# A change to a kernel

A Trainium2 kernel in raw Bass. Each change is traced through the code before it is run; then its result is given, and at the end why.

## The inputs

From the reference program:

~~~python
D_MODEL = 1024
BATCH = 1
SEQ = 512
DEPTH = 2
GRID_W = 64
CTX_LEN = 256
N_MIXERS = 2
NORM_EPS = 1e-6
MLA_HEADS = 8
QK_NOPE = 128
QK_ROPE = 64
V_DIM = 128
Q_LORA = 256
KV_LORA = 128
MLA_WIDTH = MLA_HEADS * V_DIM
MLA_IN_WIDTH = Q_LORA + KV_LORA + QK_ROPE + MLA_WIDTH
ROPE_AXIS_DIM = QK_ROPE // 2
ROPE_THETA = 10000.0
Q_BLOCK = 128
FOURIER_WIDTH = D_MODEL
FOURIER_GROUPS = 8
FOURIER_GROUP_DIM = FOURIER_WIDTH // FOURIER_GROUPS
N_MLA_LAYERS = (DEPTH + 1) // 2
N_FOURIER_LAYERS = DEPTH // 2
ADA_STD = 0.5 * D_MODEL ** -0.5
DEPTH_2 = 1
MOBA_HEADS = 8
MOBA_HEAD_DIM = 64
MOBA_BLOCK = 256
MOBA_TOPK = 3
MOBA_Q_CHUNK = 32
GLA_HEADS = 4
GLA_DK = D_MODEL // 2 // GLA_HEADS
GLA_DV = D_MODEL // GLA_HEADS
GLA_GATE_RANK = 16
GLA_GATE_TAU = 16.0
GLA_CHUNK = 64
T5_BUCKETS = 32
T5_MAX_DIST = 128
D_FF = 4 * D_MODEL
EPS = 1e-6
MOBA_WIDTH = MOBA_HEADS * MOBA_HEAD_DIM
GLA_K_WIDTH = GLA_HEADS * GLA_DK
GLA_V_WIDTH = GLA_HEADS * GLA_DV
D_IN = sum(IN_SPLIT_SIZES)
def setup_inputs(seed=0):
    out = dict(first_inputs(seed))
    for name, value in second_inputs(seed + 1).items():
        if name != "x":
            out[name + "_2"] = value
    return out
def setup_inputs(seed=0):
    import zlib
    import numpy as np
    out = dict(_drawn_inputs(seed))
    spreads = {}
    factors = {'ctx': 7.263,
     'norm_g': 8.0,
     'b_ada': 3.451,
     'mla_g_qa': 8.0,
     'mla_g_kva': 8.0,
     'moba_q_norm_g_2': 8.0,
     'moba_k_norm_g_2': 8.0,
     'gla_gate_bias_2': 4.037,
     'gla_out_norm_g_2': 3.493,
     't5_bias_2': 3.232}
    for name, (base, spread) in spreads.items():
        noise = np.random.default_rng([zlib.crc32(name.encode()), seed]).standard_normal(out[name].shape)
        drawn = base * np.exp(spread * noise) if base else spread * noise
        out[name] = jnp.asarray(drawn.astype(out[name].dtype))
    for name, factor in factors.items():
        out[name] = (out[name] * factor).astype(out[name].dtype)
    return out
~~~

## The kernel

This version passes the check below. Parts that the changes do not touch are left out, as marked.

~~~python
import math
from contextlib import ExitStack
import numpy as np
import concourse.bass as bass
from concourse import mybir
P = 128
T = 512
TC = 256
TK = T + TC
D = 1024
KC = D // P
TT = T // P
# ... lines 13 to 16 left out
ROPE = 64
# ... lines 18 to 22 left out
HALF = T // 2
MH = 8
MD = 64
# ... lines 26 to 35 left out
A0, G1, HD, MO, FG, FZ, FO, MV, MK, MS, BM, GK, GG, BG, WO, FF = (
# ... lines 37 to 64 left out
    norm = 1.0 / math.sqrt(T * GROUP)
# ... lines 66 to 92 left out
def build(nc, d):
# ... lines 94 to 98 left out
    with ctx:
# ... lines 100 to 105 left out
        HT = at("residual", 0, [P, KC, T])
        UH = at("u_hi", 16, [P, KC, T], f32r)
        UL = at("u_lo", 32, [P, KC, T], f32r)
        RAW = at("w_raw", 48, [P, 2, KC * P])
        WH = at("w_hi", 56, [P, 4, KC * P], f32r)
        WL = at("w_lo", 72, [P, 4, KC * P], f32r)
        YH = at("y_hi", 88, [P, KC, T], f32r)
        YL = at("y_lo", 104, [P, KC, T], f32r)
        SG = at("gated", 120, [P, KC, T])
# ... lines 115 to 119 left out
        ONES = at("ones", 153, [P, P])
        COLS = at("cols", 153.5, [P, P])
        ADAL = [at(f"ada_lat{n}", 154 + 0.125 * n, [P, 24]) for n in range(2)]
        ADAC = at("ada_ctx", 154.25, [P, 16])
        MULL = [at(f"mul_lat{n}", 154.375 + 0.0625 * n, [P, KC]) for n in range(2)]
# ... lines 125 to 128 left out
        NMAX = at("neg_max", 154.75, [P, 4])
        PSUM_ = at("prob_sum", 154.8125, [P, 4])
        EPST = at("eps", 154.875, [P, 1])
# ... lines 132 to 134 left out
        RS = at("rstd", 156, [P, T])
        ACC = at("sq_sum", 158, [P, T])
        SQ = at("squares", 160, [P, 2, T])
        E = at("stage", 164, [P, 2, T])
        UCH = at("uc_hi", 88, [P, KC, TC], f32r)
        UCL = at("uc_lo", 96, [P, KC, TC], f32r)
# ... lines 141 to 143 left out
        XTOK = at("x_tok", 104, [P, TT, D])
# ... lines 145 to 148 left out
        JUNK = at("junk", 170, [P, D])
        CTOK = at("ctx_tok", 174, [P, TC // P, D])
# ... lines 151 to 173 left out
        DFH, DFL = at("dft_tok_hi", 168, [P, 8, HALF], f32r), at("dft_tok_lo", 176, [P, 8, HALF], f32r)
# ... lines 175 to 179 left out
        DFR = at("dft_tok_raw", 136, [P, 8, HALF])
# ... lines 181 to 206 left out
        AMH, AML = at("attn_hi", 201, [P, T], f32r), at("attn_lo", 203, [P, T], f32r)
        AMF = at("attn", 205, [P, T])
        EB, EN = at("exp_decay", 156, [P, T]), at("exp_growth", 158, [P, T])
        GVH, GVL = at("gv_hi", 88, [P, TT, T], f32r), at("gv_lo", 104, [P, TT, T], f32r)
        QDH = [at("qdec_hi0", 112, [P, T], f32r), at("qdec_hi1", 168, [P, T], f32r)]
        QDL = [at("qdec_lo0", 114, [P, T], f32r), at("qdec_lo1", 172, [P, T], f32r)]
        DEC = at("chunk_decay", 154.6875, [P, 2, NCH])
        GSIG = at("gate_gla_sb", 168, [P, KC, T])
        KIH, KIL = at("kinv_hi", 116, [P, T], f32r), at("kinv_lo", 118, [P, T], f32r)
# ... lines 216 to 221 stand in the diff
            return ap.bitcast(f32)
        raw_full = [sem(f"raw_full{s}") for s in range(2)]
        hi_done = sem("w_hi_done")
        lo_done = sem("w_lo_done")
        tile_done = sem("tile_done")
        s_vec = sem("vec_loaded")
        s_x = sem("x_loaded")
        s_ctx = sem("ctx_loaded")
        s_const = sem("const_loaded")
        mo_half = sem("attention_out_first_half")
# ... lines 232 to 261 left out
        norm = {k: sem(f"norm_{k}") for k in ("h", "sq", "acc", "ss", "sqrt", "rstd", "e", "hi", "lo")}
        HALVES = (slice(0, HALF), slice(HALF, T))
        N0 = 4 + 2 * 4
        def so_far(n, k):
            if n == 0:
                return 0
            first = {"acc": N0 + 2, "h": N0, "sq": N0, "ss": 2, "sqrt": 2, "rstd": 2}.get(k, 2 * KC)
            return first + {"acc": KC + 2, "ss": 1, "sqrt": 1, "rstd": 1}.get(k, KC) * (n - 1)
# ... lines 270 to 474 left out
        def _(pool):
            def split_lo(t0, i, j, per=4):
                pool.wait_ge(hi_done, tile_no(t0 + 1, i, j, per))
                pool.tensor_tensor(WL[:, j, :], RAW[:, j % 2, :], f(WH[:, j, :]), ALU.subtract).then_inc(lo_done, 1)
            def clear_sum(n):
                pool.memset(ACC[:, 0:T // 2], 0.0).then_inc(norm["acc"], 1)
                pool.memset(ACC[:, T // 2:T], 0.0).then_inc(norm["acc"], 1)
                pool.wait_ge(norm["acc"], so_far(n, "acc") + 2)
            def add_square(n, c, slot):
                pool.wait_ge(norm["sq"], so_far(n, "sq") + c + 1)
                pool.wait_ge(norm["acc"], so_far(n, "acc") + c + 2)
                pool.tensor_tensor(ACC[:], ACC[:], SQ[:, slot, :], ALU.add).then_inc(norm["acc"], 1)
# ... lines 487 to 493 left out
            def head_lo(h):
                pool.wait_ge(hi_done, HD + h + 1)
                pool.tensor_tensor(WL[:, h % 4, 0:768], RAW[:, h % 2, 0:768], f(WH[:, h % 4, 0:768]), ALU.subtract).then_inc(lo_done, 1)
# ... lines 497 to 501 left out
            def add_half_square(n, cols):
                pool.wait_ge(norm["sq"], n + 1)
                pool.wait_ge(norm["acc"], n + 2)
                pool.tensor_tensor(ACC[:, cols], ACC[:, cols], SQ[:, n % 2, cols], ALU.add).then_inc(norm["acc"], 1)
# ... lines 506 to 521 left out
            pool.wait_ge(norm["rstd"], 2)
# ... lines 523 to 525 left out
            with pool.Fori(0, 2) as i:
                for j in range(4):
# ... lines 528 to 530 left out
                    pool.tensor_tensor(ACC2[:], ACC2[:], E[:, j % 2, :], ALU.add).then_inc(s2_acc, 1)
# ... lines 532 to 568 left out
        def _(act):
            def split_hi(t0, i, j, per=4):
                act.wait_ge(raw_full[j % 2], raw_count(t0, i, j, per))
                act.activation(WH[:, j, :], RAW[:, j % 2, :], ACT.Copy).then_inc(hi_done, 1)
            act.wait_ge(cols_done, 1)
            for n in range(2):
                act.activation(CACT[:, :, n], COLS[:, 8 * n:8 * n + 8], ACT.Silu).then_inc(cact_done, 1)
# ... lines 576 to 582 left out
            act.activation(RSC[:, 0:TT], RSC[:, 0:TT], ACT.Sqrt, scale=1.0 / D, bias=EPST[:]).then_inc(row_ss, 1)
            for c in range(KC):
                act.wait_ge(x_t, c + 1)
                act.activation(HT[:, c, :], bank(c % 4), ACT.Copy).then_inc(x_copied, 1)
# ... lines 587 to 597 left out
            act.activation(RSC[:, TT:6], RSC[:, TT:6], ACT.Sqrt, scale=1.0 / D, bias=EPST[:]).then_inc(row_ss, 1)
# ... lines 599 to 604 left out
            for c in range(KC):
                act.activation(UH[:, c, :], XN[:, c, :], ACT.Identity, scale=MULL[0][:, c:c + 1], bias=ADAL[0][:, c:c + 1]).then_inc(u0_hi, 1)
            for c in range(KC):
                act.wait_ge(u0_e, KC + c + 1)
                act.activation(UCH[:, c, :], E[:, c % 2, 0:TC], ACT.Copy).then_inc(u0_hi, 1)
# ... lines 610 to 624 left out
            act.activation(RQ[:], bank(6), ACT.Sqrt, scale=1.0 / QL, bias=EPST[:]).then_inc(a_sqrt, 1)
            act.wait_ge(a_ss, 4)
            act.activation(RKV[:, 0:TC], bank(4, TC, TC), ACT.Sqrt, scale=1.0 / KVL, bias=EPST[:])
            act.activation(RKV[:, TC:TK], bank(7), ACT.Sqrt, scale=1.0 / KVL, bias=EPST[:]).then_inc(a_sqrt, 1)
            def head_hi(h):
                act.wait_ge(kv_raw[h % 2], 16 * (h // 2 + 2) if h % 2 else 32 * (h // 2 + 1))
                act.wait_ge(raw_full[h % 2], raw_count(HD, None, h))
                act.activation(WH[:, h % 4, 0:768], RAW[:, h % 2, 0:768], ACT.Copy).then_inc(hi_done, 1)
# ... lines 633 to 668 left out
            def exps(j, q):
                n = 4 * j + q
                act.wait_ge(s_max, n + 1)
                act.activation(PA[:, q % 2, :], PB[:, (4 + 2 * (q % 2)) * T:(4 + 2 * (q % 2)) * T + TK], ACT.Exp, scale=MLA_SCALE,
                               bias=NMAX[:, q % 2:q % 2 + 1], accum_out=PSUM_[:, q % 2:q % 2 + 1]).then_inc(s_exp, 1)
            def turned(j, q):
                n = 4 * j + q
                act.wait_ge(t_mm, n + 1)
                act.activation(PTH[:, :, q * P:(q + 1) * P], PB[:, 2 * T:2 * T + TK].rearrange("p (k n) -> p k n", n=P),
# ... lines 678 to 681 left out
            def output(j):
                act.wait_ge(o_e, j + 1)
                act.activation(UH[:, j, :], E[:, 1, :], ACT.Copy).then_inc(o_hi, 1)
# ... lines 685 to 689 left out
            for j in range(HEADS):
# ... lines 691 to 716 left out
                    head_hi(j + 3)
                elif j >= 5:
                    split_hi(MO, None, j - 5)
            unit(LAST, O_LAT)
            output(LAST)
            split_hi(MO, None, 3)
            act.activation(DUMMY[:, 0:1], EPST[:], ACT.Sqrt)
            def half_square(n, c, cols):
                act.wait_ge(norm["h"], n + 1)
                act.wait_ge(norm["acc"], n + 1)
                act.activation(SQ[:, n % 2, cols], HT[:, c, cols], ACT.Square).then_inc(norm["sq"], 1)
            def half_root(h):
                act.wait_ge(norm["ss"], h + 1)
                act.activation(RS[:, HALVES[h]], bank(4 * h, HALF), ACT.Sqrt, scale=1.0 / D, bias=EPST[:]).then_inc(norm["sqrt"], 1)
# ... lines 731 to 737 stand in the diff
            for j in range(4):
                half_square(j, j, slice(0, T))
                split_hi(MO + 4, None, j)
# ... lines 741 to 751 stand in the diff
            act.wait_ge(s_dft, 80)
            act.activation(CDH[:], CDR[:], ACT.Copy).then_inc(df_hi, 1)
            act.activation(DFH[:], DFR[:], ACT.Copy).then_inc(df_hi, 1)
            for j in range(4):
                act.wait_ge(tile_done, FG + j + 1)
                act.activation(SG[:, j, :].rearrange("p (a n) -> p a n", a=2),
                               PB[:].rearrange("p (a n) -> p a n", a=2)[:, :, j * T:j * T + HALF], ACT.Silu)
                split_hi(FG + 4, None, j)
            for j in range(4):
                act.wait_ge(tile_done, FG + 4 + j + 1)
                act.activation(SG[:, 4 + j, :], bank(j), ACT.Silu)
                split_hi(FZ, None, j)
            with act.Fori(0, 2) as i:
                def z_in(j):
                    act.wait_ge(tile_done, tile_no(FZ + 1, i, j))
                    if j >= 2:
                        act.wait_ge(z_fold, 4 * i + (j - 1))
                    act.activation(ZR[:, j % 2, :], bank(j), ACT.Copy).then_inc(z_raw, 1)
                    split_hi(FZ + 4, i, j)
                    act.wait_ge(z_fold, 4 * i + (j + 1))
                    act.activation(ZH[:, j % 2, :], ZF[:, j % 2, :], ACT.Copy).then_inc(z_hi, 1)
                def a_in(j):
                    act.wait_ge(d_mm, 4 * i + (j + 1))
                    act.activation(AH[:, j % 2, :], PB[:, 4 * T:6 * T], ACT.Copy).then_inc(d_hi, 1)
                def y_in(j):
                    act.wait_ge(f_e, 4 * i + (j + 1))
                    act.activation(YH[:, 4 * i + j, :], E[:, j % 2, :], ACT.Copy).then_inc(f_hi, 1)
# ... lines 779 to 791 left out
            with act.Fori(0, 2) as i:
                for j in range(4):
# ... lines 794 to 800 left out
                    act.activation(E[:, j % 2, :], HT[:, c, :], ACT.Square, scale=COLS[:, bass.ds(4 * i + (fg + j), 1)])
                    act.activation(SQ[:, j % 2, :], HT[:, c, :], ACT.Square).then_inc(norm["sq"], 1)
                    act.activation(XH[:, c, :], HT[:, c, :], ACT.Copy, scale=MULC[:, bass.ds(4 * i + j, 1)]).then_inc(norm["hi"], 1)
                    split_hi(FO + 4, i, j)
            act.wait_ge(s2_mix, 1)
            act.activation(RT[:], WM[:], ACT.Sqrt, scale=1.0 / D, bias=DUMMY[:, 1:2]).then_inc(r1_sqrt, 1)
            def key_tile_hi(j):
                act.wait_ge(tile_done, MV + j + 1)
                split_hi(MK, None, j)
            def unit_hi(c):
                act.wait_ge(u0_e, 2 * KC + c + 1)
                act.activation(UH[:, c, :], E[:, c % 2, :], ACT.Copy).then_inc(u0_hi, 1)
            def next_tile_hi(n):
                act.wait_ge(tile_done, MS + n - 3)
                split_hi(MS + n - n % 4, None, n % 4)
# ... lines 816 to 818 left out
            act.activation(RS[:], RS[:], ACT.Sqrt, scale=1.0 / D, bias=DUMMY[:, 1:2]).then_inc(norm["sqrt"], 1)
            act.activation(RS1[:], bank(1), ACT.Sqrt, scale=1.0 / D, bias=EPST[:]).then_inc(r1_sqrt, 1)
# ... lines 821 to 827 left out
            for m in range(TT):
                act.activation(VH[:, m, :], bank(4 + m), ACT.Copy, scale=RT[:, m:m + 1]).then_inc(v_hi, 1)
            for n in range(3):
                next_tile_hi(n)
            def key_root(m):
                act.wait_ge(k_sum, m + 1)
                act.activation(KS[:, m, :], KS[:, m, :], ACT.Sqrt, scale=1.0 / MD, bias=EW[:, m:m + 1]).then_inc(q_rt, 1)
# ... lines 835 to 844 left out
            def query_hi(p):
                act.activation(QH[p][:], bank(q_bank(p)), ACT.Copy, scale=QGAIN[:]).then_inc(q_hi, 1)
            def query_roots(p):
                act.wait_ge(q_ss, p // 2 + 1)
                act.activation(QR[:, p:p + 2, :, :], bank(q_sum_bank(p), 16).rearrange("p (a k n) -> p a k n", a=2, n=2), ACT.Sqrt,
                               scale=1.0 / MD, bias=EPST[:]).then_inc(q_rt, 1)
# ... lines 851 to 857 left out
            for p in range(4):
                act.wait_ge(k_t, p + 1)
                act.activation(KH[:, p, :], bank(p), ACT.Copy, scale=COLS[:, K_GAIN]).then_inc(q_hi, 1)
# ... lines 861 to 912 left out
            for h in range(GH):
                act.wait_ge(l_min, h + 1)
                act.activation(BT[:, h, :], bank(h), ACT.Abs, bias=COLS[:, gb + h:gb + h + 1]).then_inc(l_abs, 1)
            act.wait_ge(l_abs, GH)
            act.activation(BT[:], BT[:], ACT.Exp, scale=-1.0).then_inc(l_abs, 1)
            act.wait_ge(l_abs, GH + 1)
            act.activation(BT[:], BT[:], ACT.Ln, bias=1.0).then_inc(l_ln, 1)
            with act.Fori(0, 2) as i:
# ... lines 921 to 924 left out
                def decays(hh):
                    n = 2 * i + hh
                    act.activation(EB[:], BT[:, n, :], ACT.Exp, scale=1.0 / TAU).then_inc(g_ex, 1)
                    act.activation(EN[:], BT[:, n, :], ACT.Exp, scale=-1.0 / TAU).then_inc(g_ex, 1)
                    act.activation(DEC[:, hh, :].unsqueeze(2), BT[:, n, :].rearrange("p (n c) -> p n c", c=CH)[:, :, CH - 1:CH],
                                   ACT.Exp, scale=1.0 / TAU).then_inc(g_ex, 1)
                def operands(hh):
                    n = 2 * i + hh
                    act.wait_ge(g_e, 4 * i + (2 * hh + 1))
                    act.activation(QDH[hh][:], E[:, 0, :], ACT.Copy).then_inc(g_hi, 1)
# ... lines 935 to 937 left out
                    act.activation(KIH[:], E[:, 1, :], ACT.Copy).then_inc(g_hi, 1)
                    act.wait_ge(kd_d, n + 1)
                    act.activation(SQ[:, 0, :], SQ[:, 0, :], ACT.Exp, scale=1.0 / TAU).then_inc(kd_x, 1)
# ... lines 941 to 953 left out
                def out_gate(j, b):
                    act.wait_ge(tile_done, tile_no(GK + 9, i, j, 12))
                    act.activation(SG[:, 4 * i + j, :], bank(b), ACT.Copy).then_inc(y_s, 1)
                    split_hi(GK + 12, i, j, 12)
                def root_silu(hh):
# ... lines 959 to 962 left out
                    act.activation(E[:, 0, :], bank(4 if hh else 1), ACT.Sqrt, scale=1.0 / DV, bias=EPST[:]).then_inc(go_rt, 1)
                    act.activation(SG[:, bass.ds(4 * i + 2 * hh, 2), :], SG[:, bass.ds(4 * i + 2 * hh, 2), :], ACT.Silu).then_inc(g_si, 1)
# ... lines 965 to 990 left out
            for c in range(KC):
                act.wait_ge(y_e, c + 1)
                act.activation(YH[:, c, :], SG[:, c, :], ACT.Copy).then_inc(y_hi, 1)
# ... lines 994 to 998 left out
            with act.Fori(0, 2) as i:
                for j in range(4):
# ... lines 1001 to 1004 left out
                    act.activation(UH[:, c, :], E[:, j % 2, :], ACT.Copy).then_inc(x_hi, 1)
            with act.Fori(0, 2) as i:
                for j in range(4):
# ... lines 1008 to 1010 left out
                    act.activation(SQ[:, j % 2, :], HT[:, c, :], ACT.Square).then_inc(norm["sq"], 1)
                    act.activation(YH[:, c, :], HT[:, c, :], ACT.Copy, scale=COLS[:, bass.ds(4 * i + (ROW["norm2"] + j), 1)])\
                        .then_inc(norm["hi"], 1)
                    split_hi(WO + 4, i, j)
            root(2, 4)
            def quarter(i):
                t0 = FF + 48 * (i is None)
                at8 = lambda k: 24 + k if i is None else 8 * i + k
                for b in range(8):
# ... lines 1020 to 1023 left out
                    act.activation(E[:, b % 2, :], bank(j), ACT.Relu).then_inc(f_r, 1)
                    split_hi(t0 + (b // 4) * 4 + 4, i, j, 16)
                    act.wait_ge(f_r, at8(b + 1))
                    act.activation(UH[:, b, :], E[:, b % 2, :], ACT.Square).then_inc(f_sq, 1)
# ... lines 1028 to 1039 left out
        def _(v):
# ... lines 1041 to 1045 left out
            v.memset(ONES[:], 1.0).then_inc(ones_set, 1)
            v.memset(EPST[:], EPS).then_inc(ones_set, 1)
# ... lines 1048 to 1061 left out
            for c in range(KC):
                v.tensor_tensor(XN[:, c, :], HT[:, c, :], bank(3), ALU.mult).then_inc(xn_done, 1)
# ... lines 1064 to 1068 left out
            v.tensor_tensor(BROW[:], PB[:, 4 * T:4 * T + TOEP], MROW[:], ALU.add).then_inc(bias_row, 1)
# ... lines 1070 to 1079 left out
            for n in range(2 * KC + 1):
# ... lines 1081 to 1089 left out
                if n >= 1:
                    m = n - 1
                    c, lat = m % KC, m < KC
                    hi, lo = (UH, UL) if lat else (UCH, UCL)
                    v.wait_ge(u0_e, n)
                    v.wait_ge(u0_hi, n)
                    v.tensor_tensor(lo[:, c, :], E[:, m % 2, 0:T if lat else TC], f(hi[:, c, :]), ALU.subtract).then_inc(u0_lo, 1)
# ... lines 1097 to 1117 left out
            rotate(KP[:, TC:TK], bank(3), E[:, 0, :]).then_inc(a_n, 1)
# ... lines 1119 to 1129 left out
            for n, (lo, hi, src) in enumerate(((KPL, KPH, KP), (CQL, CQH, CQ), (CKL, CKH, CK))):
                v.wait_ge(a_hi, n + 1)
                v.tensor_tensor(lo[:], src[:], f(hi[:]), ALU.subtract).then_inc(a_lo, 1)
# ... lines 1133 to 1137 left out
            def unit(j, u):
# ... lines 1139 to 1144 left out
                elif u == ROPED:
                    hi, lo = slice(ROPE * par, ROPE * (par + 1)), slice(ROPE * (1 - par), ROPE * (2 - par))
                    v.tensor_tensor(QPS[lo, par, :], QPF[hi, :], f(QPS[hi, par, :]), ALU.subtract).then_inc(un_lo, 1)
# ... lines 1148 to 1153 left out
            def scale(j, q):
                n, par = 4 * j + q, q % 2
                v.wait_ge(s_exp, n + 1)
                link(v.reciprocal(PSUM_[:, 2 + par:3 + par], PSUM_[:, par:par + 1]))
                v.tensor_scalar(PA[:, par, :], PA[:, par, :], PSUM_[:, 2 + par:3 + par], None, ALU.mult).then_inc(s_scaled, 1)
            def turned(j, q):
                n = 4 * j + q
                v.wait_ge(t_hi, n + 1)
                v.tensor_tensor(PTL[:, :, q * P:(q + 1) * P], PB[:, 2 * T:2 * T + TK].rearrange("p (k n) -> p k n", n=P),
                                f(PTH[:, :, q * P:(q + 1) * P]), ALU.subtract).then_inc(t_lo, 1)
            def top(j, q):
                n, par = 4 * j + q, q % 2
                v.wait_ge(s_mm, n + 1)
                link(v.reduce_max(NMAX[:, 2 + par:3 + par], PB[:, (4 + 2 * par) * T:(4 + 2 * par) * T + TK], AX))
# ... lines 1168 to 1174 left out
            def output(j):
                v.wait_ge(tile_done, HD + j + 1)
                v.tensor_tensor(E[:, 1, :], out_bank(j), SG[:, j, :], ALU.mult).then_inc(o_e, 1)
            def output_lo(j):
                v.wait_ge(o_hi, j + 1)
                v.tensor_tensor(UL[:, j, :], E[:, 1, :], f(UH[:, j, :]), ALU.subtract).then_inc(o_lo, 1)
# ... lines 1181 to 1185 left out
            scale(0, 0)
            unit(0, TURNED)
            scale(0, 1)
            for j in range(HEADS):
# ... lines 1190 to 1202 left out
                scale(j, 2)
# ... lines 1204 to 1209 left out
                scale(j, 3)
# ... lines 1211 to 1215 left out
                if nxt:
                    scale(j + 1, 0)
                    top(j + 1, 1)
                turned(j, 3)
                if nxt:
                    scale(j + 1, 1)
            unit(LAST, O_LAT)
            output(LAST)
            output_lo(LAST)
            def rstd(n):
                v.wait_ge(norm["sqrt"], so_far(n, "sqrt") + 1)
                v.reciprocal(RS[:], RS[:]).then_inc(norm["rstd"], 1)
                v.wait_ge(norm["rstd"], so_far(n, "rstd") + 1)
            def attention_added(c, out, cols):
# ... lines 1230 to 1247 stand in the diff
                attention_added(c, bank(c, HALF), HALVES[1])
            for c in range(4):
                v.wait_ge(tile_done, MO + c + 1)
                attention_added(c, bank(c), slice(0, T))
            for c in range(4, KC):
                v.wait_ge(mo_half, c - 3)
# ... lines 1254 to 1273 stand in the diff
            v.wait_ge(df_hi, 1)
            v.tensor_tensor(CDL[:], CDR[:], f(CDH[:]), ALU.subtract).then_inc(df_lo, 1)
            v.wait_ge(df_hi, 2)
            v.tensor_tensor(DFL[:], DFR[:], f(DFH[:]), ALU.subtract).then_inc(df_lo, 1)
            v.wait_ge(ada_mm, 12)
            link(v.tensor_tensor(ADAL[1][:, 16:24], mod[:, 24:32, 0], COLS[:, b0 + 40:b0 + 48], ALU.add))
            with v.Fori(0, 2) as i:
                def z_in(j):
                    v.wait_ge(z_raw, 4 * i + (j + 1))
                    if j >= 2:
                        v.wait_ge(z_lo, 4 * i + (j - 1))
                    v.tensor_tensor(ZF[:, j % 2, 0:HALF], ZR[:, j % 2, 0:HALF], ZR[:, j % 2, HALF:T], ALU.add)
                    v.tensor_tensor(ZF[:, j % 2, HALF:T], ZR[:, j % 2, 0:HALF], ZR[:, j % 2, HALF:T], ALU.subtract).then_inc(z_fold, 1)
                    v.wait_ge(z_hi, 4 * i + (j + 1))
                    v.tensor_tensor(ZL[:, j % 2, :], ZF[:, j % 2, :], f(ZH[:, j % 2, :]), ALU.subtract).then_inc(z_lo, 1)
                def a_in(j):
                    v.wait_ge(d_hi, 4 * i + (j + 1))
                    v.tensor_tensor(AL[:, j % 2, :], PB[:, 4 * T:6 * T], f(AH[:, j % 2, :]), ALU.subtract).then_inc(d_lo, 1)
                def y_in(j):
# ... lines 1293 to 1296 left out
                    v.tensor_tensor(E[:, j % 2, :].rearrange(two, two=2), bank(6 + j % 2).rearrange("p (two t) -> p two t", two=2),
                                    SG[:, 4 * i + j, :].rearrange(two, two=2), ALU.mult).then_inc(f_e, 1)
                    v.wait_ge(f_hi, 4 * i + (j + 1))
                    v.tensor_tensor(YL[:, 4 * i + j, :], E[:, j % 2, :], f(YH[:, 4 * i + j, :]), ALU.subtract).then_inc(f_lo, 1)
# ... lines 1301 to 1315 left out
            with v.Fori(0, 2) as i:
                for j in range(4):
                    c = 4 * i + j
                    v.wait_ge(tile_done, tile_no(FO + 1, i, j))
                    v.scalar_tensor_tensor(HT[:, c, :], bank(j), ADAL[1][:, bass.ds(4 * i + (16 + j), 1)], HT[:, c, :], ALU.mult, ALU.add)\
                        .then_inc(norm["h"], 1)
                    v.wait_ge(norm["hi"], so_far(1, "hi") + c + 1)
                    v.scalar_tensor_tensor(XL[:, c, :], HT[:, c, :], MULC[:, bass.ds(4 * i + j, 1)], f(XH[:, c, :]), ALU.mult, ALU.subtract)\
                        .then_inc(norm["lo"], 1)
# ... lines 1325 to 1327 left out
            v.tensor_scalar(EW[:], WM[:], EPS / D, EPS ** 3, ALU.mult, ALU.add).then_inc(s2_mix, 1)
            v.wait_ge(r1_sqrt, 1)
            v.reciprocal(RT[:], RT[:]).then_inc(w_rstd, 1)
            v.wait_ge(norm["ss"], so_far(1, "ss") + 1)
            v.wait_ge(s2_ss, 2)
            link(v.tensor_copy(RS[:], bank(1)))
            v.scalar_tensor_tensor(RS[:], RS[:], EPS, bank(2), ALU.mult, ALU.add).then_inc(s2_mix, 1)
            rstd(1)
            for c in range(KC + 1):
                if c < KC:
                    if c >= 2:
                        v.wait_ge(u0_lo, 2 * KC + c - 1)
                    v.scalar_tensor_tensor(E[:, c % 2, :], HT[:, c, :], MULC[:, c:c + 1], RS[:], ALU.mult, ALU.mult).then_inc(u0_e, 1)
                if c >= 1:
                    m = c - 1
                    v.wait_ge(u0_hi, 2 * KC + c)
                    v.tensor_tensor(UL[:, m, :], E[:, m % 2, :], f(UH[:, m, :]), ALU.subtract).then_inc(u0_lo, 1)
# ... lines 1345 to 1348 left out
            link(v.reciprocal(RS1[:], RS1[:]))
            def final_gain(c0, c1):
                for c in range(c0, c1):
                    v.scalar_tensor_tensor(HT[:, c, :], HT[:, c, :], COLS[:, fg + c:fg + c + 1], RS1[:], ALU.mult, ALU.mult)
# ... lines 1353 to 1392 left out
            def scale(m, q):
# ... lines 1394 to 1449 left out
            with v.Fori(0, 2) as i:
                steps.loop(i, 2 * 7)
                def operands(hh):
                    n = 2 * i + hh
                    v.wait_ge(g_ex, 6 * i + (3 * hh + 1))
                    v.scalar_tensor_tensor(E[:, 0, :], GQK[:, hh, :], DK ** -0.5, EB[:], ALU.mult, ALU.mult).then_inc(g_e, 1)
                    v.wait_ge(g_ex, 6 * i + (3 * hh + 2))
                    v.tensor_tensor(E[:, 1, :], GQK[:, 2 + hh, :], EN[:], ALU.mult).then_inc(g_e, 1)
# ... lines 1458 to 1461 left out
                    v.tensor_tensor(QDL[hh][:], E[:, 0, :], f(QDH[hh][:]), ALU.subtract).then_inc(g_lo, 1)
                    v.wait_ge(g_hi, 4 * i + (2 * hh + 2))
                    v.tensor_tensor(KIL[:], E[:, 1, :], f(KIH[:]), ALU.subtract).then_inc(g_lo, 1)
# ... lines 1465 to 1488 left out
                def normed(hh):
# ... lines 1490 to 1494 left out
                    for x in range(2):
                        v.scalar_tensor_tensor(tmp[x], bank(2 + x), COLS[:, og + x:og + x + 1], E[:, 0, :], ALU.mult, ALU.mult).then_inc(on_done, 1)
                    v.wait_ge(on_done, 4 * i + (2 * hh + 3))
                    v.wait_ge(g_si, n + 1)
                    for x in range(2):
                        c = 4 * i + 2 * hh + x
                        v.tensor_tensor(SG[:, c, :], SG[:, c, :], tmp[x], ALU.mult).then_inc(y_e, 1)
# ... lines 1502 to 1519 left out
            for c in range(KC):
                v.wait_ge(y_hi, c + 1)
                v.tensor_tensor(YL[:, c, :], SG[:, c, :], f(YH[:, c, :]), ALU.subtract).then_inc(y_lo, 1)
            with v.Fori(0, 2) as i:
                steps.loop(i, 4)
                for j in range(4):
# ... lines 1526 to 1529 left out
                    v.tensor_tensor(E[:, j % 2, :], E[:, j % 2, :], MX[:, c, :], ALU.add).then_inc(x_e, 1)
                    v.wait_ge(x_hi, c + 1)
                    v.tensor_tensor(UL[:, c, :], E[:, j % 2, :], f(UH[:, c, :]), ALU.subtract).then_inc(x_lo, 1)
            steps.leave(2)
            with v.Fori(0, 2) as i:
                for j in range(4):
                    c = 4 * i + j
                    v.wait_ge(tile_done, tile_no(WO + 1, i, j))
                    v.tensor_tensor(HT[:, c, :], bank(j), HT[:, c, :], ALU.add).then_inc(norm["h"], 1)
                    v.wait_ge(norm["hi"], so_far(2, "hi") + c + 1)
                    v.scalar_tensor_tensor(YL[:, c, :], HT[:, c, :], COLS[:, bass.ds(4 * i + (ROW["norm2"] + j), 1)], f(YH[:, c, :]),
                                           ALU.mult, ALU.subtract).then_inc(norm["lo"], 1)
            rstd(2)
            link(v.tensor_tensor(RS[:], RS[:], RS[:], ALU.mult))
            def quarter(i):
                t0 = FF + 48 * (i is None)
                at8 = lambda k: 24 + k if i is None else 8 * i + k
                for b in range(8):
# ... lines 1548 to 1550 left out
                    v.tensor_tensor(UL[:, b, :], SQ[:, b % 2, :], f(UH[:, b, :]), ALU.subtract).then_inc(f_ylo, 1)
                for b in range(8):
                    v.wait_ge(tile_done, tile_no(t0 + 8 + (b // 4) * 4 + 1, i, b % 4, 16))
                    link(v.tensor_tensor(FTMP[:, b % 2, :], bank(b % 4), RS[:], ALU.mult))
                    v.tensor_tensor(HT[:, b, :], FTMP[:, b % 2, :], HT[:, b, :], ALU.add).then_inc(f_h, 1)
# ... lines 1556 to 1563 left out
        def _(pe):
            def three(out, ah, al, bh, bl, first, last):
                pe.matmul(out, ah, bh, start=first, stop=False)
                pe.matmul(out, ah, bl, start=False, stop=False)
                return pe.matmul(out, al, bh, start=False, stop=last)
            def wsl(w, j, k):
                return w[:, j, k * P:(k + 1) * P]
            def product(t, j, xh, xl, n=KC, ready=None, before=0):
                pe.wait_ge(lo_done, t + 1)
                for k in range(n):
                    if ready is not None:
                        pe.wait_ge(ready, before + (k + 1))
# ... lines 1576 to 1627 left out
            for j in range(4):
# ... lines 1629 to 1642 left out
                if j == 2:
                    for n in range(2):
                        pe.wait_ge(a_sq, n + 1)
                        pe.matmul(bank(6), ONES[:], SQ[:, n, :], start=n == 0, stop=n == 1).then_inc(a_ss, 1)
            pe.wait_ge(a_sq, 3)
            pe.matmul(bank(4, TC, TC), ONES[:], SQ[:, 1, 0:TC], start=True, stop=True).then_inc(a_ss, 1)
            pe.wait_ge(a_sq, 4)
            pe.matmul(bank(7), ONES[:], SQ[:, 0, :], start=True, stop=True).then_inc(a_ss, 1)
# ... lines 1651 to 1663 left out
            def unit(j, u):
# ... lines 1665 to 1680 left out
                if u == NOPED or u == ROPED:
                    for k in range(2):
                        mm = three(out, wq(WH, k, NOPE * u), wq(WL, k, NOPE * u), CQH[:, k, :], CQL[:, k, :], k == 0, k == 1)
                elif u == K_LAT:
                    mm = three(out, wk(WH), wk(WL), CKH[:, TC:TK], CKL[:, TC:TK], True, True)
                else:
                    mm = three(out, wk(WH), wk(WL), CKH[:, 0:TC], CKL[:, 0:TC], True, True)
                mm.then_inc(un_mm, 1)
            def scores(j, q):
# ... lines 1690 to 1695 left out
                for b, (k0, k1) in enumerate(((0, T), (T, TK))):
                    out = bank(4 + 2 * par + b, k1 - k0)
                    three(out, QNH[:, j % 2, s], QNL[:, j % 2, s], KNH[j % 2][:, k0:k1], KNL[j % 2][:, k0:k1], True, False)
                    pe.matmul(out, QPS[:, j % 2, s], KPH[:, k0:k1], start=False, stop=False)
                    mm = pe.matmul(out, QPS[:, j % 2, s], KPL[:, k0:k1], start=False, stop=True)
# ... lines 1701 to 1708 left out
            def weigh(j, q0=0, q1=4):
# ... lines 1710 to 1713 left out
                for k in range(TK // P):
                    mm = three(unit_out(j, O_LAT)[:, s], CTH[:, k, :], CTL[:, k, :], PTH[:, k, s], PTL[:, k, s], k == 0, k == TK // P - 1)
                if q1 == 4:
                    mm.then_inc(un_mm, 1)
            def output(j):
                pe.wait_ge(un_lo, unit_no(j, O_LAT) if j >= LAST - 1 else unit_no(j + 2, K_LAT))
                s = slice(512 + P, 512 + 2 * P)
                three(out_bank(j), WH[:, j % 4, s], WL[:, j % 4, s], OLH[:], OLL[:], True, True).then_inc(tile_done, 1)
# ... lines 1722 to 1752 left out
            weigh(LAST, 2, 3)
            weigh(LAST, 3, 4)
            for j in range(4):
                pe.wait_ge(lo_done, MO + j + 1)
                for k in range(KC):
                    if j == 0:
                        if k == 4:
                            output(LAST)
                        pe.wait_ge(o_lo, k + 1)
                    mm = three(bank(j), wsl(WH, j, k), wsl(WL, j, k), UH[:, k, :], UL[:, k, :], k == 0, k == KC - 1)
                mm.then_inc(tile_done, 1)
            def half_sums(h):
                pe.wait_ge(norm["acc"], 2 + 4 + 4 * (h + 1))
                pe.matmul(bank(4 * h, HALF), ONES[:], ACC[:, HALVES[h]], start=True, stop=True).then_inc(norm["ss"], 1)
            def half_tile(h, j, k0=0, k1=KC, ready=False):
                for k in range(k0, k1):
                    if ready:
                        pe.wait_ge(norm["lo"], KC * h + k + 1)
                    mm = three(bank(4 * h + j, HALF), wsl(WH, j, k), wsl(WL, j, k), UH[:, k, HALVES[h]], UL[:, k, HALVES[h]],
                               k == 0, k == KC - 1)
                return mm
            for j in range(4):
                pe.wait_ge(lo_done, MO + 4 + j + 1)
                half_tile(0, j).then_inc(mo_half, 1)
            half_tile(1, 0, 0, 6)
            half_sums(0)
            half_tile(1, 0, 6, KC).then_inc(tile_done, 1)
            for j in range(1, 4):
                half_tile(1, j).then_inc(tile_done, 1)
            def sums(n, b):
                pe.wait_ge(norm["acc"], so_far(n, "acc") + KC + 2)
# ... lines 1784 to 1792 stand in the diff
                product(FG + 4 + j, j, UH, UL)
            for r in range(6, 8):
                modulation(r)
            pe.wait_ge(s_mask, 16)
            pe.wait_ge(df_lo, 2)
            with pe.Fori(0, 2) as i:
                def dims(j):
                    pe.wait_ge(z_lo, 4 * i + (j + 1))
                    if j >= 1:
                        pe.wait_ge(d_lo, 4 * i + j)
                    for q in range(4):
                        s = slice(q * P, (q + 1) * P)
                        mm = three(bank(4, 2 * GROUP, 2 * GROUP * q), ZH[:, j % 2, s], ZL[:, j % 2, s], CDH[:], CDL[:], True, True)
                    mm.then_inc(d_mm, 1)
                def toks(j):
# ... lines 1808 to 1810 left out
                    for odd in range(2):
                        for k in range(4):
# ... lines 1813 to 1815 left out
                            mm = three(bank(6 + j % 2, HALF, HALF * odd), AH[:, j % 2, s], AL[:, j % 2, s],
                                       DFH[:, mat, :], DFL[:, mat, :], k == 0, k == 3)
                    mm.then_inc(f_mm, 1)
                def lin(j):
                    product(tile_no(FZ, i, j), j, UH, UL)
# ... lines 1821 to 1832 left out
            linear(FO, YH, YL, ready=f_lo)
            def rows_tile(t, j, b, ready=None):
                pe.wait_ge(lo_done, t + j + 1)
                for k in range(2):
                    if ready is not None:
                        pe.wait_ge(ready, so_far(1, "lo") + 2 * j + k + 1)
                    n = slice(k * T, (k + 1) * T)
                    for m in range(TT):
                        s = slice(m * P, (m + 1) * P)
                        mm = three(bank(b + m), XH[:, 2 * j + k, s], XL[:, 2 * j + k, s], WH[:, j, n], WL[:, j, n],
                                   2 * j + k == 0, 2 * j + k == KC - 1)
                mm.then_inc(tile_done, 1)
            rows_tile(MV, 0, 4, ready=norm["lo"])
            rows_tile(MV, 1, 4, ready=norm["lo"])
            pe.wait_ge(norm["acc"], so_far(1, "acc") + KC + 2)
            pe.wait_ge(s2_acc, KC + 1)
            for a, acc in enumerate((ACC, ACC2)):
                for m in range(TT):
                    mm = pe.matmul(bank(0, 2, 2 * (4 * a + m)), acc[:, m * P:(m + 1) * P], ONES[:, 0:2], start=True, stop=True)
            mm.then_inc(s2_ss, 1)
            sums(1, 1)
            pe.matmul(bank(2), ONES[:], ACC2[:], start=True, stop=True).then_inc(s2_ss, 1)
            rows_tile(MV, 2, 4, ready=norm["lo"])
            rows_tile(MV, 3, 4, ready=norm["lo"])
# ... lines 1857 to 1859 left out
            def tile(n, b, k0=0, k1=KC):
                if k0 == 0:
                    pe.wait_ge(lo_done, MS + n + 1)
                for k in range(k0, k1):
                    mm = three(bank(b), wsl(WH, n % 4, k), wsl(WL, n % 4, k), UH[:, k, :], UL[:, k, :], k == 0, k == KC - 1)
                if k1 == KC:
# ... lines 1866 to 2119 left out
~~~

## The check

Each version is built for the chip and then run in the instruction-level simulator with its race detector on. The run must end, and the outputs must be finite and agree with the reference within bounds. A version can fail by a data race, a semaphore race, a deadlock, NaN or inf, wrong values, a read of memory that it has not written, or a refusal by the build. The simulator fills memory that was never written with NaN and refuses most reads of bytes that still belong to an earlier tile. The race detector takes semaphore waits and drains, with what follows from them, as order. Queue order serves between TensorE's matmuls and transposes, except in the row-tile case below; on another engine it does not order a compute instruction's write after an earlier compute instruction's read, whatever the distance. It also counts as data races, when nothing orders them, two engines on one PSUM bank and 32-partition quadrant, reads included; two matmuls from different row tiles of one tiling mode into one bank and quadrant; and two Pool instructions in which different Q7 cores both read or both write the same 16 partitions, the cores being counted from each operand's start partition. A wait on an engine's compute instruction covers its earlier compute instructions. Most reads of SBUF or PSUM bytes last written under another tensor's name are refused, padding included.

## Change 1, to the kernel above

~~~diff
--- before.py
+++ after.py
@@ -216,6 +216,10 @@
         PB = ctx.enter_context(nc.psum_tensor("psum", [P, 8 * T], f32))
         def bank(b, n=T, o=0):
             return PB[:, b * T + o:b * T + o + n]
+        def norm_stage(h, c):
+            return bank(4 * h + c % 3, HALF)
+        def norm_rstd(h):
+            return bank(4 * h + 3, HALF)
         def kv_bank(c):
             return bank(4 + 2 * (c % 2) + c // 4, DV, (c // 2) % 2 * DV)
         def f(ap):
@@ -731,7 +735,7 @@
             def half_hi(h, c):
                 n = KC * h + c
                 act.wait_ge(norm["e"], n + 1)
-                act.activation(UH[:, c, HALVES[h]], E[:, n % 2, HALVES[h]], ACT.Identity, bias=ADAL[1][:, c:c + 1]).then_inc(norm["hi"], 1)
+                act.activation(UH[:, c, HALVES[h]], norm_stage(h, c), ACT.Identity, bias=ADAL[1][:, c:c + 1]).then_inc(norm["hi"], 1)
             def root(n, b):
                 act.wait_ge(norm["ss"], so_far(n, "ss") + 1)
                 act.activation(RS[:], bank(b), ACT.Sqrt, scale=1.0 / D, bias=EPST[:]).then_inc(norm["sqrt"], 1)
@@ -741,11 +745,13 @@
             for j in range(4):
                 half_square(4 + j, 4 + j, HALVES[0])
             half_root(0)
-            for j in range(4):
+            half_square(8, 4, HALVES[1])
+            split_hi(FG, None, 0)
+            for j, chunks in ((1, (0, 1, 2)), (2, (3, 4, 5)), (3, (6, 7))):
+                for c in chunks:
+                    half_hi(0, c)
                 half_square(8 + j, 4 + j, HALVES[1])
                 split_hi(FG, None, j)
-                for c in {0: (0,), 1: (1, 2, 3, 4), 2: (5, 6, 7)}.get(j, ()):
-                    half_hi(0, c)
             half_root(1)
             for c in range(KC):
                 half_hi(1, c)
@@ -1230,18 +1236,17 @@
                 v.scalar_tensor_tensor(HT[:, c, cols], out, ADAL[0][:, 16 + c:17 + c], HT[:, c, cols], ALU.mult, ALU.add).then_inc(norm["h"], 1)
             def half_rstd(h):
                 v.wait_ge(norm["sqrt"], h + 1)
-                v.reciprocal(RS[:, HALVES[h]], RS[:, HALVES[h]]).then_inc(norm["rstd"], 1)
+                v.reciprocal(norm_rstd(h), RS[:, HALVES[h]]).then_inc(norm["rstd"], 1)
                 v.wait_ge(norm["rstd"], h + 1)
             def half_e(h, c):
-                n = KC * h + c
-                if n >= 2:
-                    v.wait_ge(norm["lo"], n - 1)
-                v.scalar_tensor_tensor(E[:, n % 2, HALVES[h]], HT[:, c, HALVES[h]], MULL[1][:, c:c + 1], RS[:, HALVES[h]],
+                if c >= 3:
+                    v.wait_ge(norm["lo"], KC * h + c - 2)
+                v.scalar_tensor_tensor(norm_stage(h, c), HT[:, c, HALVES[h]], MULL[1][:, c:c + 1], norm_rstd(h),
                                        ALU.mult, ALU.mult).then_inc(norm["e"], 1)
             def half_lo(h, c):
                 n = KC * h + c
                 v.wait_ge(norm["hi"], n + 1)
-                v.scalar_tensor_tensor(UL[:, c, HALVES[h]], E[:, n % 2, HALVES[h]], ADAL[1][:, c:c + 1], f(UH[:, c, HALVES[h]]),
+                v.scalar_tensor_tensor(UL[:, c, HALVES[h]], norm_stage(h, c), ADAL[1][:, c:c + 1], f(UH[:, c, HALVES[h]]),
                                        ALU.add, ALU.subtract).then_inc(norm["lo"], 1)
             def second_half(c):
                 v.wait_ge(tile_done, MO + c + 1)
@@ -1254,20 +1259,22 @@
                 attention_added(c, bank(c - 4, HALF), HALVES[0])
             second_half(4)
             half_rstd(0)
-            for c in range(KC + 1):
-                if c < KC:
-                    half_e(0, c)
-                if c >= 1:
-                    half_lo(0, c - 1)
-                if c == 1 or c == 5:
-                    second_half(5 if c == 1 else 6)
+            half_e(0, 0)
+            half_e(0, 1)
+            for c in range(KC):
+                if c < KC - 2:
+                    half_e(0, c + 2)
+                half_lo(0, c)
+                if c == 0 or c == 3:
+                    second_half(5 if c == 0 else 6)
             second_half(7)
             half_rstd(1)
-            for c in range(KC + 1):
-                if c < KC:
-                    half_e(1, c)
-                if c >= 1:
-                    half_lo(1, c - 1)
+            half_e(1, 0)
+            half_e(1, 1)
+            for c in range(KC):
+                if c < KC - 2:
+                    half_e(1, c + 2)
+                half_lo(1, c)
             v.wait_ge(norm["lo"], 2 * KC)
             for r in range(6, 8):
                 modulation(r)
@@ -1784,9 +1791,12 @@
                 pe.matmul(bank(b), ONES[:], ACC[:], start=True, stop=True).then_inc(norm["ss"], 1)
             for j in range(4):
                 pe.wait_ge(lo_done, FG + j + 1)
-                half_tile(0, j, ready=j == 0)
-                if j == 0:
+                if j == 1:
+                    half_tile(0, j, 0, 3)
                     half_sums(1)
+                    half_tile(0, j, 3, KC)
+                else:
+                    half_tile(0, j, ready=j == 0)
             for j in range(4):
                 half_tile(1, j, ready=j == 0).then_inc(tile_done, 1)
             for j in range(4):
~~~

### Trace

1. The hunks in order.
- Hunk 1 adds `norm_stage(h, c)`, columns 0:256 of bank 4h + c%3, and `norm_rstd(h)`, columns 0:256 of bank 4h+3.
- Hunk 2: `half_hi` reads `norm_stage(h, c)` instead of E.
- Hunk 3 reorders ScalarE: `half_square(8..11)`, `split_hi(FG, None, 0..3)` and `half_hi(0, c)` in groups (0,1,2), (3,4,5), (6,7).
- Hunk 4: `half_rstd` writes its reciprocal to PSUM. `half_e` writes the stage, waiting on `norm["lo"]` only from c = 3. `half_lo` reads the stage.
- Hunk 5: VectorE runs `half_e` two chunks ahead, and `second_half(5)`, `second_half(6)` move to c = 0 and c = 3.
- Hunk 6: TensorE puts `half_sums(1)` inside FG tile 1, after k = 2. Tile 0 keeps `ready=True`.

2. Operand legality. `v.reciprocal(norm_rstd(h), RS[...])` is fp32 from SBUF to PSUM. `half_e` takes HT from SBUF and one PSUM tensor; its scalar `MULL[1]` is in SBUF. `half_lo` takes the PSUM stage and UH from SBUF. The Trainium skill's PSUM page permits VectorE and ScalarE to read PSUM and write 4-byte dtypes, with at most one PSUM tensor input per VectorE instruction. Each instruction has at most one. Legal.

3. Who writes the new bytes first? `norm_rstd(0)` (bank 3) is written after `norm["sqrt"] >= 1`, and `v.wait_ge(norm["rstd"], h + 1)` precedes the reads in `half_e`. `norm_stage(0, 0)` is written by `half_e(0, 0)`; `half_hi` waits `norm["e"] >= n + 1`. No unwritten read.

4. Does the first use of banks 0 to 3 meet old attention output? `attention_added(c, bank(c - 4, HALF), HALVES[0])` for c = 4..7 reads banks 0..3 after `mo_half` reaches c-3, on VectorE itself, and those reads increment `norm["h"]`. `half_square` of n = 4..7 waits h >= n+1, which feeds the squares, the sums and `half_root(0)`. `half_sums(0)` writes bank 0, `half_root(0)` reads it and increments `sqrt`, and VectorE waits `sqrt >= 1`. TensorE is then in banks 4..7 for `half_tile(1, j)`. Banks 0..3 are free at that time.

5. Ring reuse between VectorE and ScalarE. c = 0: bank 0, c = 1: bank 1, c = 2: bank 2, c = 3: bank 0 again. `half_e(0, 3)` waits lo >= 0+3-2 = 1. `half_lo(0, 0)` posts lo = 1 after waiting hi >= 1, so both readers of chunk 0 are finished. Middle trip c = 5: bank 2, waits lo >= 3, chunk 2 finished. Last, c = 7: bank 1, waits lo >= 5, chunk 4 finished. While ScalarE reads chunk c+1, VectorE touches chunk c or c+2, or bank 3: always other banks. Between these two engines the ring holds. For h = 1, `half_e(1, 3)` waits lo >= 9, equally right.

6. Deadlock question: does the new ScalarE order close a cycle with VectorE? `half_square(8, 4, HALVES[1])` waits h >= 9. Eight increments precede, and `second_half(4)` is the ninth, before `half_rstd(0)`. Then `half_hi(0, 0..2)` need e = 1..3, issued before `half_lo(0, 0)`. `half_square(9, ...)` waits h >= 10, from `second_half(5)` after `half_lo(0, 0)`. VectorE reaches it with hi = 1. At j = 2, `half_hi(0, 5)` needs e = 6; `half_e(0, 5)` is issued at c = 3 before `half_lo(0, 3)` and waits lo >= 3, for which hi = 3 suffices. `half_square(10, ...)` needs h = 11, from `second_half(6)` after `half_lo(0, 3)`, which needs hi = 4: already issued. `half_hi(0, 6)` and `(0, 7)` need e = 7 and 8, at c = 4 and 5. `half_square(11, ...)` needs h = 12, from `second_half(7)` after the loop. No cycle in the printed lines; the Pool and DMA ordering is left out.

7. TensorE after the attention tiles. The FG loop runs, for j = 0, `half_tile(0, 0, ready=True)`. Its output is `bank(4 * h + j, HALF)` = `bank(0, HALF)`, that is PSUM columns 0:256 of bank 0. `norm_stage(0, 0)`, `(0, 3)` and `(0, 6)` are exactly those bytes. Is TensorE held until the stage is finished?
The waits before its first matmul are `pe.wait_ge(lo_done, FG + 1)` and `pe.wait_ge(norm["lo"], KC * h + k + 1)` with h = 0, k = 0, so lo >= 1.
The first is posted by Pool after `split_hi(FG, None, 0)`, which ScalarE now issues before any `half_hi(0, c)`; its wait says nothing of chunk 3. The second is met by `half_lo(0, 0)`.

8. The opposite direction: is VectorE held until TensorE has finished? `half_e(0, 3)` waits only lo >= 1. Before it stands `second_half(5)`, waiting `tile_done >= MO + 6`, an increment by attention tile `half_tile(1, 1)`, earlier than the FG tile. `second_half(6)` and `second_half(7)` likewise wait on MO tiles 7 and 8. FG half 0 tiles carry no increment at all. So nothing orders the k = 0 matmuls on bank 0 against `half_e(0, 3)`'s write, `half_hi(0, 3)`'s read, or `half_lo(0, 3)`'s read. The k = 1 and k = 2 groups wait only lo >= 2 and 3 and collide with the same accesses.

9. Is the conflict escaped by quadrant or columns? Both operands span all 128 partitions and start at column 0 of bank 0. The Trainium skill's PSUM page says a TensorE write and a VectorE or ScalarE access in one bank and quadrant must be kept apart by a semaphore, columns notwithstanding. Here even the bytes coincide. Chunk 6 adds the same: `half_e(0, 6)` waits lo >= 4 while TensorE at k = 3 also waits lo >= 4. Previously the stage lay in E, so the accumulating bank had no other user.

10. Data effect: a stage write over a partial sum, followed by accumulating matmuls, would also spoil the sums, as engine writes do not change the written bits. That would surface later than the unordered pair.

11. Remaining places. FG tiles 1 to 3 of half 0 follow the k = 7 wait lo >= 8, so banks 1, 2 and 3 are finished with chunks 0..7. `half_sums(1)` writes bank 4 after acc >= 14; all second-half residual reads precede that, and `half_root(1)` precedes `half_rstd(1)`. It does not depend on half 1's lo, so no cycle. `half_tile(1, 0, ready=True)` writes bank 4 from lo >= 9, while `half_e(1, 3)` writes bank 4 from lo >= 9: the same fault a second time.

12. Weighing. The ring, the operands and the VectorE/ScalarE handshakes close. The bank 0 overlap between the FG tile's accumulation and `norm_stage(0, 3)` has no ordering in either direction on any schedule, and comes before any output comparison. The bank 4 repeat and the spoiled values rank after it. The forecast is a data race on PSUM bank 0.

Verdict before the run: it fails with a data race (chance of passing: 2 in 100).

### Result

The version failed with a data race.

~~~text
PsumBankConflict: PSUM bank conflict (core 0): PE WRITE(psum) and the earlier Activation READ(psum) both use PSUM bank 0, partitions 0-31, and nothing orders them: the earlier instruction is Activation instruction #223 and engine PE is only synchronized with Activation instructions through #218.
Prior Instruction I-2009 : ACT Activation wait:S[norm_e]>=4 out=[dt.float32r@u_hi_50_set+1536:[[4096, 128], [1, 256]]] in=[dt.float32@psum_set:[[4096, 128], [1, 256]], dt.float32@ada_lat1_69_set+3:[[24, 128], [1, 1]], 1, 0] func=ActivationFunctionType.Identity  update:S[norm_hi]++1
Current Instruction I-7503 :  PE Matmult wait:S[norm_lo]>=1 out=[dt.float32@psum_set:[[4096, 128], [1, 256]]] in=[dt.float32r@u_hi_50_set:[[4096, 128], [1, 256]], dt.float32r@w_hi_53_set:[[4096, 128], [1, 128]]] start_tensor_calc=True stop_tensor_calc=False tile_size=(128, 128) tile_position=(0, 0) 
~~~

## Trying a fix

Steps 7 to 9 found this: Activation #223 is `half_hi(0, 3)`, `norm_e` >= 4, and the PE matmul is `half_tile(0, 0)` at k = 0, `norm_lo` >= 1. The tile must wait for chunk 6, the last in bank 0; step 11's bank 4 likewise.

~~~diff
--- before.py
+++ after.py
@@ -1775,5 +1775,5 @@
                 for k in range(k0, k1):
                     if ready:
-                        pe.wait_ge(norm["lo"], KC * h + k + 1)
+                        pe.wait_ge(norm["lo"], KC * h + max(k + 1, KC - 1))
                     mm = three(bank(4 * h + j, HALF), wsl(WH, j, k), wsl(WL, j, k), UH[:, k, HALVES[h]], UL[:, k, HALVES[h]],
                                k == 0, k == KC - 1)
~~~

The first matmul now waits `norm["lo"]` >= 7, or 15 for half 1. `half_lo` of chunk 6 posts that after `norm["hi"]`, so VectorE and ScalarE have left bank 0 or 4; chunk 7 and the reciprocal lie in other banks. At k = 7 the old count stands. No VectorE wait gains a TensorE dependence: the second-half attention tiles precede FG, and `half_sums(1)` already followed lo >= 8. Left-out Pool order remains the risk. Chance of passing: 88 in 100.

The patched version passed the check.

The run confirms that the one changed wait removes the race and that no hang follows; the patched version was not run on a chip. It cures the fault: the tile starts only when chunk 6 is finished in bank 0. It gives up the chunk-by-chunk overlap of tile 0's first six groups with the norm. The same line mends bank 4 for half 1, a place no run tested alone.

## Why change 1 failed

The rule, from the stated check, is that two engines on one PSUM bank and quadrant must be ordered, whatever the columns. Before the change the lines of this tile stood too, but the stage lay in `E`, in SBUF, so a wait for the first finished chunk was enough for its first matmul.

A chip could meet this fault too. The Trainium skill's PSUM page has accesses that overlap in time raise `PSUM_COLLISION`, with colliding reads mostly returning wrong data, and stage writes could overwrite partial sums.

The trace in hindsight. The forecast was right, by the reported cause. Steps 7 and 8 decided it, and step 8 names the very read of `half_hi(0, 3)` that the message reports.

Step 8 is partly false: the "k = 1 and k = 2 groups wait only lo >= 2 and 3 and collide with the same accesses". VectorE issues `half_e(0, 3)` before `half_lo(0, 1)`, which posts lo = 2, so its write is covered from k = 1 on. Of chunk 3's accesses, only the reads by ScalarE and VectorE stay open there.

Step 5 lists too few VectorE accesses. While ScalarE reads chunk c+1, VectorE may also touch chunk c-1 or c+3: `half_e(0, 2)` can run during `half_hi(0, 0)`, and `half_lo(0, 1)` during `half_hi(0, 3)`. Also `second_half(5)` and `second_half(6)` read banks 5 and 6. All of these lie in other banks, so the step's conclusion holds.

The bank 4 repeat in step 11 follows from the code but was never reported, as the first run stopped at bank 0. Step 6 left Pool and DMA ordering open; the patched version keeps the changed ScalarE and VectorE order and ran to its end, so no hang follows there.

To carry over. When staging moves from SBUF into PSUM banks that a matmul group also fills, check that every access by another engine to a shared bank is ordered before or after each matmul of the group. A wait for the first ready chunk says nothing of later chunks staged in the same bank.
